# A change to a kernel

A Trainium2 kernel in Tile for eight cores. Each change is traced through the code before it is run; then its result is given, and at the end why.

## The inputs

From the reference program:

~~~python
D_MODEL = 2048
BATCH = 1
SEQ = 256
DEPTH = 1
GRID_W = 64
HEAD_DIM = 128
N_Q_HEADS = 16
N_KV_HEADS = 4
Q_BLOCK = 128
ROPE_THETA = 10000.0
ROPE_AXIS_DIM = HEAD_DIM // 2
HGRN_HEADS = D_MODEL // 128
HGRN_EXPAND = 128
HGRN_HEAD_V = D_MODEL // HGRN_HEADS
HGRN_CHUNK = 64
D_FF = 4 * D_MODEL
PLE_DIM = 256
EPS = 1e-6
ATTN_Q = N_Q_HEADS * HEAD_DIM
ATTN_KV = N_KV_HEADS * HEAD_DIM
HGRN_K = HGRN_HEADS * HGRN_EXPAND
HGRN_V = HGRN_HEADS * HGRN_HEAD_V
IN_SPLITS = (ATTN_Q, ATTN_KV, ATTN_KV, HGRN_K, HGRN_K, HGRN_K, HGRN_V, HGRN_V, D_MODEL, D_MODEL)
D_IN = ATTN_Q + 2 * ATTN_KV + 3 * HGRN_K + 2 * HGRN_V + 2 * D_MODEL
kernel_name = "hybrid_gqa_axialrope_hgrn2_bidir_gated_merge"
_drawn_inputs = setup_float32
def setup_float32(seed: int = 0) -> dict:
    key = jax.random.key(0)
    ks = jax.random.split(key, 20)
    f32 = jnp.float32
    nrm = lambda k, shape, scale: jax.random.normal(k, shape, f32) * scale
    gain = lambda k, shape: 1.0 + 0.05 * jax.random.normal(k, shape, f32)
    return {
        "x": jax.random.normal(ks[0], (BATCH, SEQ, D_MODEL), f32),
        "p": jax.random.normal(ks[1], (DEPTH, BATCH, SEQ, PLE_DIM), f32),
        "g_mix": gain(ks[2], (DEPTH, D_MODEL)),
        "w_in": nrm(ks[3], (DEPTH, D_MODEL, D_IN), D_MODEL ** -0.5),
        "g_q": gain(ks[4], (DEPTH, HEAD_DIM)),
        "g_k": gain(ks[5], (DEPTH, HEAD_DIM)),
        "w_o_attn": nrm(ks[6], (DEPTH, ATTN_Q, D_MODEL), ATTN_Q ** -0.5),
        "hgrn_lb": nrm(ks[7], (DEPTH + 1, 2, HGRN_K), 0.5),
        "g_hgrn": gain(ks[8], (DEPTH, HGRN_HEAD_V)),
        "w_o_hgrn": nrm(ks[9], (DEPTH, HGRN_V, D_MODEL), HGRN_V ** -0.5),
        "w_out": nrm(ks[10], (DEPTH, D_MODEL, D_MODEL), D_MODEL ** -0.5),
        "g_mlp": gain(ks[11], (DEPTH, D_MODEL)),
        "w_up": nrm(ks[12], (DEPTH, D_MODEL, D_FF), D_MODEL ** -0.5),
        "w_down": nrm(ks[13], (DEPTH, D_FF, D_MODEL), D_FF ** -0.5),
        "g_ple": gain(ks[14], (DEPTH, D_MODEL)),
        "w_ple_gate": nrm(ks[15], (DEPTH, D_MODEL, D_MODEL), D_MODEL ** -0.5),
        "w_ple": nrm(ks[16], (DEPTH, PLE_DIM, D_MODEL), PLE_DIM ** -0.5),
        "g_final": gain(ks[17], (D_MODEL,)),
    }
def setup_float32(seed=0):
    import zlib
    import numpy as np
    out = dict(_drawn_inputs(seed))
    spreads = {}
    factors = {'g_q': 8.0, 'g_k': 8.0, 'hgrn_lb': 3.826, 'g_hgrn': 3.318, 'g_ple': 26.018}
    for name, (base, spread) in spreads.items():
        noise = np.random.default_rng([zlib.crc32(name.encode()), seed]).standard_normal(out[name].shape)
        drawn = base * np.exp(spread * noise) if base else spread * noise
        out[name] = __import__('jax').numpy.asarray(drawn.astype(out[name].dtype))
    for name, factor in factors.items():
        out[name] = (out[name] * factor).astype(out[name].dtype)
    return out
def setup_inputs():
    return {k: jnp.asarray(v).astype(jnp.bfloat16) for k, v in setup_float32(0).items()}
~~~

## The kernel

This version passes the check below. Parts that the changes do not touch are left out, as marked.

~~~python
import ml_dtypes
import numpy as np
import concourse.bass as bass
from concourse import mybir
BF = mybir.dt.bfloat16
F32 = mybir.dt.float32
AF = mybir.ActivationFunctionType
ALU = mybir.AluOpType
AX = mybir.AxisListType
S = 256
D = 2048
KT = D // 128
EPS = 1e-6
GRID_W = 64
THETA = 10000.0
GATE_FLOOR = -10.0
SIG_FLOOR = -40.0
OFF = dict(q=0, k=2048, v=2560, qr=3072, ff=5120, fb=7168, i=9216, g=11264, ga=13312, gr=15360)
def input_shard_spec():
    a = ("core_a", "core_b", "hbm")
    return {
        "w_o_attn": (None, None, a),
# ... lines 23 to 25 left out
        "w_down": (None, None, a),
        "w_ple_gate": (None, None, a),
        "w_ple": (None, None, a),
        "hgrn_lb": (None, None, a),
# ... lines 30 to 33 left out
def rope_consts():
    t = np.arange(S)
    inv = THETA ** (-np.arange(0, 64, 2, dtype=np.float32) / 64.0)
    ar = (t // GRID_W)[:, None].astype(np.float32) * inv[None, :]
    ac = (t % GRID_W)[:, None].astype(np.float32) * inv[None, :]
    c = np.concatenate([np.cos(ar), np.cos(ar), np.cos(ac), np.cos(ac)], axis=1)
    s = np.concatenate([-np.sin(ar), np.sin(ar), -np.sin(ac), np.sin(ac)], axis=1)
    cs = np.stack([c, s], axis=1).reshape(2, 128, 2, 128).transpose(1, 0, 2, 3)
    return np.ascontiguousarray(cs.astype(np.float32)).reshape(128, 512)
LEVELS = (64, 32, 16, 8)
def mask_consts():
    m = np.zeros((128, 6, 128), dtype=np.float32)
    s = np.arange(128)[:, None]
    t = np.arange(128)[None, :]
    for n, b in enumerate(LEVELS):
        m[:, n, :] = ((s // (2 * b)) == (t // (2 * b))) & ((s // b) != (t // b))
    same = (s // 8) == (t // 8)
    m[:, 4, :] = same & (s <= t)
    m[:, 5, :] = same & (s >= t)
    return m.reshape(128, 768).astype(ml_dtypes.bfloat16)
def kernel(tc, ins, outs):
    nc = tc.nc
    out = outs[0]
    G = [list(range(8))]
# ... lines 58 to 61 left out
    with (
        tc.sbuf_pool(name="const", bufs=1) as cp,
        tc.sbuf_pool(name="wts", bufs=8) as wp,
        tc.sbuf_pool(name="rem", bufs=1) as rp,
        tc.sbuf_pool(name="loc", bufs=1) as lp,
        tc.psum_pool(name="mm", bufs=6) as pp,
        tc.psum_pool(name="sm", bufs=2) as sp,
    ):
# ... lines 70 to 72 left out
        def mm_tile(name):
            return pp.tile([128, 512], F32, name=name, tag="mm")
        def sm_tile(name, shape=(128, 512), dt=F32):
            return sp.tile(list(shape), dt, name=name, tag="sm")
        E = mybir.EngineType
        ALL = {E.PE, E.Activation, E.DVE, E.Pool, E.SP}
        def tt(eng, o, a, b, op):
            eng.tensor_tensor(o, a, b, op)
        oa_all = rp.tile([128, 8, 512], BF, name="oa_all")
        oh_all = rp.tile([128, 8, 512], BF, name="oh_all")
        mx_all = [rp.tile([128, 8, 256], BF, name=f"mx_all{b}") for b in range(2)]
        x1_all = [rp.tile([128, 8, 256], BF, name=f"x1_all{b}") for b in range(2)]
        kv_all = mx_all[0]
        x2_all = x1_all
        fin_all = [rp.tile([128, 8, 256], BF, name=f"fin_all{b}") for b in range(2)]
        fs_all = [rp.tile([128, 8, 2], F32, name=f"fs_all{b}") for b in range(2)]
        u_all = [
            [t[:, :, 256 * b:256 * b + 256] for t in (oa_all, oh_all) for b in range(2)],
            [t[:] for t in mx_all + fin_all],
        ]
        ss_all = [rp.tile([8, 128], F32, name=f"ss_all{b}") for b in range(2)]
        ss_all2 = [rp.tile([8, 128], F32, name=f"ss_allb{b}") for b in range(2)]
        shared = [oa_all, oh_all] + mx_all + x1_all + fin_all + fs_all + ss_all + ss_all2
        win = ins["w_in"][0].rearrange("(k p) n -> p k n", p=128)
        with (
            tc.collective(replica_groups=G, shared_outs=[t[:] for t in shared], sems=28) as cc,
            tc.manual_schedule(engines=ALL),
        ):
            sem_i = [0]
            def bcast(dst, src, pattern="R p f -> S p R f", mode="repeat"):
                s = cc.sems[sem_i[0]]
                sem_i[0] += 1
                inc = cc.remote_dma_broadcast_einops(dst, src, remote_sem=s, **{mode: pattern})
                trig = cc.last_trigger
                cc.wait_inc(s, inc, acquire=[dst])
                return trig
            hT = wp.tile([128, KT, S], BF, name="hT", tag="w")
            nc.vector.memset(hT[:, 0, 0:1], 0.0)
            nc.scalar.preload_act_table_set("natural_log_exp_and_others")
            ident = cp.tile([128, 128], BF, name="ident")
            nc.scalar.dma_start(out=ident[:], in_=c_ident[:, :])
            x_sb = [lp.tile([128, D], BF, name=f"x{i}", tag="t4k", bufs=5) for i in range(2)]
            for i in range(2):
                nc.sync.dma_start(out=x_sb[i][:], in_=ins["x"][0, 128 * i:128 * i + 128, :])
            graw = cp.tile([32, 128], BF, name="graw")
# ... lines 118 to 120 left out
            identf = cp.tile([128, 128], F32, name="identf")
            def w_cols(name, off, parts=1):
                w = wp.tile([128, KT, 256], BF, name=name, tag="w")
                n = KT // parts
                for c in range(parts):
                    nc.sync.dma_start(out=w[:, n * c:n * c + n, :], in_=win[:, n * c:n * c + n, bass.ds(pid * 256 + off, 256)])
                return w
            w_ff = w_cols("w_ff", OFF["ff"], 2)
            w_fb = w_cols("w_fb", OFF["fb"])
            rope = lp.tile([128, 2, 2, 128], F32, name="rope", tag="t2k", bufs=6)
            nc.sync.dma_start(out=rope[:].rearrange("p a b c -> p (a b c)"), in_=c_rope[:, :])
            gqk = cp.tile([128, 2, 128], BF, name="gqk")
            nc.sync.dma_start(out=gqk[:, 0, :], in_=ins["g_q"][0].partition_broadcast(128))
            nc.sync.dma_start(out=gqk[:, 1, :], in_=ins["g_k"][0].partition_broadcast(128))
            par = cp.tile([128, 3], F32, name="par")
            nc.sync.dma_start(out=par[:, 0:1], in_=c_par[bass.ds(pid, 1), :].rearrange("o p -> p o"))
            w_kv = wp.tile([128, KT, 128], BF, name="w_kv", tag="w")
# ... lines 138 to 142 left out
            graw2 = cp.tile([32, 128], BF, name="graw2")
# ... lines 144 to 147 left out
            mask = cp.tile([128, 6, 128], BF, name="mask")
            nc.sync.dma_start(out=mask[:].rearrange("p a b -> p (a b)"), in_=c_mask[:, :])
            p_sb = cp.tile([128, 2, 256], BF, name="p_sb")
            nc.sync.dma_start(out=p_sb[:], in_=ins["p"][0, 0].rearrange("(i t) c -> t i c", t=128))
            wple = cp.tile([128, 2, 256], BF, name="wple")
            nc.sync.dma_start(out=wple[:], in_=ins["w_ple"][0].rearrange("(k p) n -> p k n", p=128))
            xown = cp.tile([128, 2, 256], BF, name="xown")
# ... lines 155 to 158 left out
            gfin = cp.tile([128, 256], BF, name="gfin")
# ... lines 160 to 162 left out
            def after(d, trig):
                if trig is not None:
                    tc.add_manual_dep(
                        d.ins, trig.ins.name,
                        mybir.DependencyInfo(mybir.DependencyClass.Sync, mybir.DependencyReason.DATA), reason="load order",
                    )
            def w_full(name, key, trig=None, parts=2):
                w = wp.tile([128, KT, 256], BF, name=name, tag="w")
                n = KT // parts
                v = ins[key][0].rearrange("(k p) n -> p k n", p=128)
                for c in range(parts):
                    after(nc.sync.dma_start(out=w[:, n * c:n * c + n, :], in_=v[:, n * c:n * c + n, :]), trig)
                return w
            w_up, w_dn = [], []
            def load_up(c, trigs):
                w = wp.tile([128, KT, 256], BF, name=f"w_up{c}", tag="w")
                for h in range(2):
                    after(nc.sync.dma_start(out=w[:, 8 * h:8 * h + 8], in_=ins["w_up"][0].rearrange("(k p) n -> p k n", p=128)[:, 8 * h:8 * h + 8, 256 * c:256 * c + 256]), trigs[h])
                w_up.append(w)
            def load_up_half(w, c, h, trig):
                after(nc.sync.dma_start(out=w[:, 8 * h:8 * h + 8], in_=ins["w_up"][0].rearrange("(k p) n -> p k n", p=128)[:, 8 * h:8 * h + 8, 256 * c:256 * c + 256]), trig)
            def load_dn(c, trig=None):
                w = wp.tile([128, 2, 8, 256], BF, name=f"w_dn{c}", tag="w")
                v = ins["w_down"][0].rearrange("(r c h p) n -> p c h r n", r=8, c=4, h=2)
                for h in range(2):
                    after(nc.sync.dma_start(out=w[:, h], in_=v[:, c, h]), trig)
                w_dn.append(w)
            gT = cp.tile([128, 32], F32, name="gT")
            tps = []
            groups = ((0, 4), (4, 4), (8, 4), (12, 2), (14, 2))
            for k0, nk in groups:
                tp = pp.tile([128, 4, 256], BF, name="tp", tag="mm")
                tps.append(tp)
                for j in range(nk):
                    nc.tensor.transpose(tp[:, j, 0:128], x_sb[0][:, 128 * (k0 + j):128 * (k0 + j) + 128], ident[:])
            gps = sm_tile("gps", (128, 1024), BF)
            nc.tensor.transpose(gps[:, 0:32], graw[:], ident[0:32, 0:32])
            nc.vector.tensor_copy(gT[:], gps[:, 0:32])
            nc.vector.tensor_copy(identf[:], ident[:])
            onesc = cp.tile([128, 1], BF, name="onesc")
            nc.vector.memset(onesc[:], 1.0)
            ones8 = cp.tile([8, 128], F32, name="ones8")
            nc.vector.memset(ones8[:], 1.0)
            onesf = lp.tile([128, 128], F32, name="onesf", tag="sq", bufs=2)
            nc.vector.memset(onesf[:], 1.0)
            epsc = cp.tile([128, 1], F32, name="epsc")
            nc.vector.memset(epsc[:], EPS)
            C = lp.tile([128, 2, 2, S + 4], F32, name="C")
            nc.vector.memset(C[:, :, :, 0:1], 0.0)
            def rsqrt_mean(dst, ss, n):
                nc.scalar.activation(dst, ss, AF.Ln, scale=1.0 / n, bias=epsc[0:dst.shape[0], :])
                nc.scalar.activation(dst, dst, AF.Exp, scale=-0.5)
            st = cp.tile([128, 4, 2], F32, name="st")
            junk = lp.tile([128, D], BF, name="junk", tag="t4k", bufs=5)
            nc.scalar.activation(junk[:], x_sb[0][:], AF.Square, accum_out=st[:, 0, 0:1])
            for n, (k0, nk) in enumerate(groups):
# ... lines 219 to 221 left out
                for j in range(nk):
                    k = k0 + j
                    if n in (1, 4):
                        nc.scalar.activation(hT[:, k, :], tp[:, j, :], AF.Copy, scale=gT[:, k:k + 1])
                    else:
                        nc.vector.tensor_scalar(hT[:, k, :], tp[:, j, :], gT[:, k:k + 1], None, ALU.mult)
            junk = lp.tile([128, D], BF, name="junk", tag="t4k", bufs=5)
# ... lines 229 to 234 left out
            rs, rs2, lnrs = st[:, 1], st[:, 2], st[:, 3]
            nc.scalar.activation(lnrs, rs, AF.Ln)
            diag = lp.tile([128, 2, 128], F32, name="diag", tag="t1k", bufs=2)
            for i in range(2):
# ... lines 239 to 241 left out
            lbw = cp.tile([128, 4, 4], F32, name="lbw")
# ... lines 243 to 245 left out
            nc.scalar.activation(ltmp, ltmp, AF.Exp)
            nc.scalar.activation(ltmp, ltmp, AF.Ln, bias=1.0)
            nc.scalar.activation(lb, ltmp, AF.Exp, scale=-1.0)
            nc.vector.tensor_scalar(omlb, lb, -1.0, 1.0, ALU.mult, ALU.add)
            nc.vector.tensor_scalar(nomlb, lb, 1.0, None, ALU.subtract)
            def proj_T(ps, w, j):
                for k in range(KT):
                    nc.tensor.matmul(
                        ps[:, 256 * j:256 * j + 256], lhsT=w[:, k, 128 * j:128 * j + 128], rhs=hT[:, k, :],
                        start=(k == 0), stop=(k == KT - 1),
                    )
            def proj_t(ps, o_, w, i):
                for k in range(KT):
                    nc.tensor.matmul(
                        ps[:, o_:o_ + 256], lhsT=hT[:, k, 128 * i:128 * i + 128], rhs=w[:, k, :],
                        start=(k == 0), stop=(k == KT - 1),
                    )
            def sig_chain(t):
                nc.scalar.activation(t, t, AF.Exp, scale=-1.0)
                nc.scalar.activation(t, t, AF.Ln, bias=1.0)
                nc.scalar.activation(t, t, AF.Exp, scale=-1.0)
            ropeg = cp.tile([128, 2, 2, 2, 128], F32, name="ropeg")
            for g in (1, 0):
# ... lines 269 to 275 left out
            rsB = cp.tile([128, S], F32, name="rsB")
            rsB2 = rsB[:].unsqueeze(1).to_broadcast([128, 2, S])
            ef = lp.tile([128, 2, 2, S], F32, name="ef", tag="t4k", bufs=5)
            l1 = lp.tile([128, 2, 2, S], F32, name="l1", tag="t4k", bufs=5)
            l2 = lp.tile([128, 2, 2, S], F32, name="l2", tag="t4k", bufs=5)
            kk = lp.tile([128, 2, 2, S], BF, name="kk")
            psf = [mm_tile("ps_f") for d in range(2)]
            proj_T(psf[0], w_ff, 0)
            proj_T(psf[0], w_ff, 1)
            pr_ = sm_tile("ps_rs")
            for i in range(2):
                nc.tensor.matmul(pr_[:, 128 * i:128 * i + 128], lhsT=onesf[:], rhs=diag[:, i], start=True, stop=True)
            proj_T(psf[1], w_fb, 0)
            proj_T(psf[1], w_fb, 1)
# ... lines 290 to 297 left out
            qn = lp.tile([128, 2, 3, 128], F32, name="qn", tag="t3k", bufs=2)
            qb = lp.tile([128, 2, 3, 128], F32, name="qb", tag="t3k", bufs=2)
            qsq = lp.tile([128, 128], F32, name="qsq")
            qst = lp.tile([128, 2, 3, 2], F32, name="qst")
            qkn = lp.tile([128, 2, 2, 128], BF, name="qkn")
            ps_q = [mm_tile(f"ps_q{i}") for i in range(2)]
            kvb = lp.tile([128, 2, 128], BF, name="kvb")
            kvl = lp.tile([128, 2, 2, 128], BF, name="kvl")
            def rope_sq(i, n):
                ps, c0 = (ps_q[i], 128 * n) if n < 2 else (ps_kv[i], 0)
                nc.scalar.activation(qsq[:], ps[:, c0:c0 + 128], AF.Square, accum_out=qst[:, i, n, 0:1])
            def rope_rs(i, ns):
                sl = slice(ns[0], ns[-1] + 1)
                nc.scalar.activation(qst[:, i, sl, 1], qst[:, i, sl, 0], AF.Ln, scale=rs2[:, i:i + 1], bias=epsc[:])
                nc.scalar.activation(qst[:, i, sl, 1], qst[:, i, sl, 1], AF.Exp, scale=-0.5, bias=lnrs[:, i:i + 1])
            def rope_part(i, n):
                ps, c0 = (ps_q[i], 128 * n) if n < 2 else (ps_kv[i], 0)
                nc.vector.tensor_tensor(qn[:, i, n], ps[:, c0:c0 + 128], ropeg[:, i, n // 2, 0], ALU.mult)
                for hf in range(2):
                    o_ = qb[:, i, n].rearrange("p (a h c) -> p a h c", a=2, h=2)[:, :, hf]
                    x_ = ps[:, c0:c0 + 128].rearrange("p (a h c) -> p a h c", a=2, h=2)[:, :, 1 - hf]
                    s_ = ropeg[:, i, n // 2, 1].rearrange("p (a h c) -> p a h c", a=2, h=2)[:, :, hf]
                    nc.vector.tensor_tensor(o_, x_, s_, ALU.mult)
            def kv_part(i):
                rope_sq(i, 2)
                nc.scalar.activation(qst[:, i, 2, 1:2], qst[:, i, 2, 0:1], AF.Ln, scale=rs2[:, i:i + 1], bias=epsc[:])
                nc.scalar.activation(qst[:, i, 2, 1:2], qst[:, i, 2, 1:2], AF.Exp, scale=par[:, 2:3], bias=lnrs[:, i:i + 1])
                nc.vector.tensor_scalar(kvb[:, i], qn[:, i, 2], qst[:, i, 2, 1:2], None, ALU.mult)
            def mask_kv():
                nc.vector.tensor_scalar(par[:, 1:2], par[:, 0:1], -1.0, 1.0, ALU.mult, ALU.add)
                nc.vector.tensor_scalar(par[:, 2:3], par[:, 1:2], -0.5, None, ALU.mult)
                nc.vector.tensor_scalar(ropeg[:, :, 1, 0], ropeg[:, :, 1, 0], par[:, 1:2], par[:, 0:1], ALU.mult, ALU.add)
                nc.vector.tensor_scalar(ropeg[:, :, 1, 1], ropeg[:, :, 1, 1], par[:, 1:2], None, ALU.mult)
            def scan(d):
                for h in range(2):
                    nc.vector.tensor_tensor_scan(C[:, d, h, 1:S + 1], l2[:, d, h], l1[:, d, h], 0.0, ALU.add, ALU.subtract)
            for d in range(2):
# ... lines 335 to 338 left out
                else:
                    scan(0)
                nc.scalar.activation(ef[:, d], ef[:, d], AF.Exp, scale=-1.0)
                nc.scalar.activation(l1[:, d], ef[:, d], AF.Ln, bias=1.0)
                for h in range(2):
                    nc.scalar.activation(l2[:, d, h], ef[:, d, h], AF.Ln, bias=1.0, scale=lb[:, 2 * d + h:2 * d + h + 1])
            qt, kt_, larg = {}, {}, {}
            def lev_args(eng, b, ds=(0, 1)):
                npair = S // (2 * b)
                if b not in larg:
                    larg[b] = lp.tile([128, 2, 2, S], F32, name="lev_a", tag="t4k", bufs=5)
                arg = larg[b]
                for d in ds:
                    for h in range(2):
                        def half(shift, f):
                            v = C[:, d, h, shift:shift + S].rearrange("p (n f b) -> p n f b", f=2, b=b)
                            return v[:, :, f]
                        ref = C[:, d, h, 0:S].rearrange("p (n f b) -> p n f b", f=2, b=b)[:, :, 1, 0:1].to_broadcast([128, npair, b])
                        def dst(qk, f):
                            return arg[:, qk, h].rearrange("p (n f b) -> p n f b", f=2, b=b)[:, :, f]
                        if d == 0:
# ... lines 360 to 364 left out
            def lev_exp(b):
                e = lp.tile([128, 2, 2, S], BF, name="lev_e", tag="t2k", bufs=6)
                nc.scalar.activation(e[:], larg[b][:], AF.Exp)
                return e
            def lev_mult(b, e, eng=nc.vector):
                qt[b] = lp.tile([128, 2, S], BF, name=f"qt{b}")
                kt_[b] = lp.tile([128, 2, S], BF, name=f"kt{b}")
                eng.tensor_tensor(qt[b][:], qq[:], e[:, 0], ALU.mult)
                for h in range(2):
                    for f in range(2):
                        v = lambda ap: ap.rearrange("p (n f b) -> p n f b", f=2, b=b)[:, :, f]
                        eng.tensor_tensor(v(kt_[b][:, h]), v(kk[:, f, h]), v(e[:, 1, h]), ALU.mult)
            def leaf_args(eng):
                lf = lp.tile([128, 2, 2, S], F32, name="lf", tag="t4k", bufs=5)
                for d in range(2):
                    for h in range(2):
# ... lines 381 to 386 left out
                        else:
                            tt(eng, o_, r, v, ALU.subtract)
                return lf
            lev_args(nc.gpsimd, 128, (0,))
            lev_args(nc.gpsimd, 64, (0,))
# ... lines 392 to 395 left out
            for i in range(2):
                kv_part(i)
            bcast(kv_all[:], kvb[:].rearrange("p i d -> p (i d)"))
            lev_args(nc.gpsimd, 128, (1,))
            lev_args(nc.gpsimd, 64, (1,))
            nc.scalar.activation(ef[:], l1[:], AF.Exp, scale=-1.0)
            for d in range(2):
                for h in range(2):
# ... lines 404 to 408 left out
            qx = lp.tile([128, 2, S], F32, name="qx", tag="t2k", bufs=6)
            qe = lp.tile([128, 2, S], F32, name="qe", tag="t2k", bufs=6)
# ... lines 411 to 416 left out
            for i in range(2):
# ... lines 418 to 423 left out
                if i == 0:
                    qq = lp.tile([128, 2, S], BF, name="qq")
                    nc.vector.tensor_tensor(qq[:], qx[:], qe[:], ALU.mult)
                    lep = lp.tile([128, 2, 2, S], BF, name="lev_e", tag="t2k", bufs=6)
                    nc.scalar.activation(lep[:], lf[:], AF.Exp)
                    lem = lp.tile([128, 2, 2, S], BF, name="lev_e", tag="t2k", bufs=6)
                    nc.scalar.activation(lem[:], lf[:], AF.Exp, scale=-1.0)
            lq = lp.tile([128, 2, 2, S], BF, name="lq", tag="t2k", bufs=6)
            lk = lp.tile([128, 2, 2, S], BF, name="lk", tag="t2k", bufs=6)
# ... lines 433 to 441 left out
            vv = lp.tile([128, 2, 256], BF, name="vv")
            gx = lp.tile([128, 2, 256], F32, name="gx")
            ge = lp.tile([128, 2, 256], F32, name="ge", tag="t4k", bufs=5)
# ... lines 445 to 447 left out
            qkT = lp.tile([128, 3, S], BF, name="qkT")
            tp = sm_tile("tpq", (128, 1024), BF)
            for n in range(3):
                for i in range(2):
# ... lines 452 to 455 left out
            for i in range(2):
                nc.scalar.activation(vv[:, i], ps_i[i][:, 0:256], AF.Copy, scale=rs[:, i:i + 1])
            ps_g = [mm_tile(f"ps_g{i}") for i in range(2)]
            proj_t(ps_g[0], 0, w_g, 0)
            pr = lp.tile([128, 2, 2, S], BF, name="pr", tag="t2k", bufs=6)
            mxs = lp.tile([128, 2, 2, 2], F32, name="mxs")
            for h in range(2):
                ps = mm_tile("ps_s")
                for i in range(2):
                    nc.tensor.matmul(ps[:, 256 * i:256 * i + 256], lhsT=qkT[:, h, 128 * i:128 * i + 128], rhs=qkT[:, 2, :], start=True, stop=True)
                nc.vector.tensor_reduce(mxs[:, h, 0], ps[:].rearrange("p (i k) -> p i k", i=2), axis=AX.X, op=ALU.max, negate=False)
                nc.vector.tensor_tensor(mxs[:, h, 0], mxs[:, h, 0], qst[:, :, h, 1], ALU.mult)
                for i in range(2):
                    nc.scalar.activation(
                        pr[:, h, i], ps[:, 256 * i:256 * i + 256], AF.Exp, bias=mxs[:, h, 0, i:i + 1], scale=qst[:, i, h, 0:1],
                        accum_out=mxs[:, h, 1, i:i + 1],
                    )
# ... lines 473 to 484 left out
            gT2 = cp.tile([128, 32], F32, name="gT2")
            gps = sm_tile("gps2", (128, 1024), BF)
            nc.tensor.transpose(gps[:, 0:32], graw2[:], ident[0:32, 0:32])
            nc.vector.tensor_copy(gT2[:], gps[:, 0:32])
            gs = lp.tile([128, 2, 2, S], F32, name="gs")
            def gate_evac(n, j, src):
                nc.vector.tensor_tensor(gs[:, n, j], src, rsB[:], ALU.mult)
                nc.vector.tensor_scalar(gs[:, n, j], gs[:, n, j], SIG_FLOOR, None, ALU.max)
            ps_ga = mm_tile("ps_ga")
            proj_T(ps_ga, w_ga, 0)
            prT = lp.tile([128, 2, 2, S], BF, name="prT", tag="t2k", bufs=6)
            o_at = cp.tile([128, 2, S], BF, name="o_at")
            for h in range(2):
                tp = sm_tile("tpp", (128, 1024), BF)
                for kt in range(2):
                    for i in range(2):
# ... lines 501 to 511 left out
            g_oa = nc.scalar.activation(o_at[:].rearrange("p h t -> p (h t)"), pso[:], AF.Copy)
            w_oa = w_full("w_oa", "w_o_attn")
            w_oh = w_full("w_oh", "w_o_hgrn")
            bcast(oa_all[:], o_at[:].rearrange("p h t -> p (h t)"))
            w_ot = w_full("w_ot", "w_out")
            load_up(0, (g_oa, g_oa))
            sig_chain(ge[:])
            nc.gpsimd.tensor_tensor(gx[:], gx[:], ge[:], ALU.mult)
            cross = lp.tile([128, 2, 2, 128], BF, name="cross", tag="t1k", bufs=2)
            ps = mm_tile("ps_x")
            for h in range(2):
                for i in range(2):
                    nc.tensor.matmul(
                        ps[:, 256 * h + 128 * i:256 * h + 128 * i + 128],
                        lhsT=kt_[128][:, h, 128 * (1 - i):128 * (1 - i) + 128], rhs=qt[128][:, h, 128 * i:128 * i + 128],
                        start=True, stop=True,
                    )
            nc.scalar.activation(cross[:].rearrange("p h i t -> p (h i t)"), ps[:], AF.Copy)
            scm = [lp.tile([128, 2, 6, 128], BF, name=f"scm{i}", tag="t3k", bufs=2) for i in range(2)]
            for i in range(2):
                for h in range(2):
                    sl = slice(128 * i, 128 * i + 128)
                    ps = mm_tile("ps_l")
                    for n, b in enumerate(LEVELS):
                        nc.tensor.matmul(ps[:, 128 * n:128 * n + 128], lhsT=kt_[b][:, h, sl], rhs=qt[b][:, h, sl], start=True, stop=True)
                    nc.vector.tensor_tensor(scm[i][:, h, 0:4].rearrange("p n t -> p (n t)"), ps[:], mask[:, 0:4].rearrange("p n t -> p (n t)"), ALU.mult)
                ps = mm_tile("ps_lf")
                for h in range(2):
                    for d in range(2):
                        nc.tensor.matmul(ps[:, 256 * h + 128 * d:256 * h + 128 * d + 128], lhsT=lk[:, d, h, sl], rhs=lq[:, d, h, sl], start=True, stop=True)
                nc.vector.tensor_tensor(
                    scm[i][:, :, 4:6], ps[:].rearrange("p (h n t) -> p h n t", h=2, n=2),
# ... lines 544 to 546 left out
            def proj_gr(j):
                for k in range(KT):
                    nc.tensor.matmul(ps_gr[j][:, 0:256], lhsT=w_gr[:, k, 128 * j:128 * j + 128], rhs=hT[:, k, :], start=(k == 0), stop=(k == KT - 1))
            proj_gr(0)
            on = lp.tile([128, 2, 2, 128], BF, name="on", tag="t1k", bufs=2)
            ost = lp.tile([128, 2, 2, 2], F32, name="ost")
            o_hg = cp.tile([128, 2, S], BF, name="o_hg")
            for i in range(2):
                ps = mm_tile("ps_o")
                for h in range(2):
                    o_ = ps[:, 128 * h:128 * h + 128]
                    nc.tensor.matmul(o_, lhsT=cross[:, h, i], rhs=vv[:, 1 - i, 128 * h:128 * h + 128], start=True, stop=False)
                    for n in range(6):
                        nc.tensor.matmul(o_, lhsT=scm[i][:, h, n], rhs=vv[:, i, 128 * h:128 * h + 128], start=False, stop=(n == 5))
                for h in range(2):
                    nc.scalar.activation(qsq[:], ps[:, 128 * h:128 * h + 128], AF.Square, accum_out=ost[:, i, h, 0:1])
# ... lines 563 to 567 left out
            ya = [mm_tile(f"ps_ya{b}") for b in range(2)]
            def y_proj(ps, c0, w, src, b, j):
                for k in range(KT):
                    r, hh = divmod(k, 2)
                    nc.tensor.matmul(
                        ps[:, c0:c0 + 128], lhsT=w[:, k, 128 * j:128 * j + 128],
                        rhs=src[:, r, 256 * hh + 128 * b:256 * hh + 128 * b + 128],
                        start=(k == 0), stop=(k == KT - 1),
                    )
            y_proj(ya[0], 0, w_oa, oa_all, 0, 0)
            y_proj(ya[0], 128, w_oa, oa_all, 0, 1)
            tp = sm_tile("tpo", (128, 1024), BF)
            for h in range(2):
                for i in range(2):
                    nc.tensor.transpose(tp[:, 256 * h + 128 * i:256 * h + 128 * i + 128], on[:, i, h], ident[:])
            g_oh = nc.vector.tensor_scalar(o_hg[:].rearrange("p h t -> p (h t)"), tp[:, 0:512], gT2[:, 4:5], None, ALU.mult)
            bcast(oh_all[:], o_hg[:].rearrange("p h t -> p (h t)"))
            load_up(1, (g_oh, g_oh))
            tpe = sm_tile("tpe", (128, 1024), BF)
            for k in range(2):
                for i in range(2):
# ... lines 589 to 594 left out
            pT = cp.tile([128, 2, S], BF, name="pT")
            pw = cp.tile([128, 2, 256], F32, name="pw")
            nc.vector.tensor_copy(pT[:].rearrange("p k t -> p (k t)"), tpe[:, 0:512])
            y_proj(ya[1], 0, w_oa, oa_all, 1, 0)
            y_proj(ya[1], 128, w_oa, oa_all, 1, 1)
            proj_gr(1)
            gate_evac(1, 1, ps_gr[1][:, 0:256])
            sig_chain(gs[:, 1, 1])
            x1 = [lp.tile([128, 2, 128], F32, name=f"x1_{b}") for b in range(2)]
            x1g = [cp.tile([128, 2, 128], BF, name=f"x1g{b}") for b in range(2)]
            mixd = [cp.tile([128, 2, 128], BF, name=f"mixd{b}") for b in range(2)]
            for b in range(2):
                tb = slice(128 * b, 128 * b + 128)
                ma = lp.tile([128, 2, 128], F32, name="ma", tag="t2k", bufs=6)
                nc.vector.tensor_tensor(ma[:], ya[b][:, 0:256].rearrange("p (j t) -> p j t", j=2), gs[:, 0, :, tb], ALU.mult)
                for j in range(2):
                    yh = mm_tile("ps_yh")
                    y_proj(yh, 0, w_oh, oh_all, b, j)
                    mb = lp.tile([128, 128], F32, name="mb", tag="t2k", bufs=6)
                    nc.vector.tensor_tensor(mb[:], yh[:, 0:128], gs[:, 1, j, tb], ALU.mult)
                    g_mx = nc.vector.tensor_tensor(mixd[b][:, j], mb[:], ma[:, j], ALU.add)
                bcast(mx_all[b][:], mixd[b][:].rearrange("p j t -> p (j t)"))
            w_up.append(wp.tile([128, KT, 256], BF, name="w_up2", tag="w"))
            load_up_half(w_up[2], 2, 0, g_mx)
            ps = mm_tile("ps_pw")
            for i in range(2):
                for k in range(2):
                    nc.tensor.matmul(ps[:, 256 * i:256 * i + 256], lhsT=pT[:, k, 128 * i:128 * i + 128], rhs=wple[:, k], start=(k == 0), stop=(k == 1))
            nc.scalar.activation(pw[:].rearrange("p i c -> p (i c)"), ps[:], AF.Copy)
            ssl = [cp.tile([1, 128], F32, name=f"ssl{b}", tag="ssl", bufs=2) for b in range(2)]
            ssl2 = [cp.tile([1, 128], F32, name=f"sslb{b}", tag="ssl", bufs=2) for b in range(2)]
            sq = {}
            def sumsq_sq(key, src):
                sq[key] = lp.tile([128, 2, 128], BF, name="sq", tag="sq", bufs=2)
                nc.scalar.activation(sq[key][:], src, AF.Square)
            def sumsq_send(key, loc, dst):
                pq = sm_tile("pq")
                for j in range(2):
                    nc.tensor.matmul(pq[0:1, 0:128], lhsT=onesc[:], rhs=sq[key][:, j], start=(j == 0), stop=(j == 1))
                nc.vector.tensor_copy(loc[:], pq[0:1, 0:128])
                bcast(dst[:], loc[:], "R p f -> S (R p) f")
            def sumsq_recv(dst, src, power):
                pq = sm_tile("pq2")
                nc.tensor.matmul(pq[:, 0:128], lhsT=ones8[:], rhs=src[:], start=True, stop=True)
                nc.scalar.activation(dst, pq[:, 0:128], AF.Ln, scale=1.0 / D, bias=epsc[:])
                nc.scalar.activation(dst, dst, AF.Exp, scale=power)
            for b in range(2):
                for j in range(2):
                    ps = mm_tile("ps_x1")
                    o_ = ps[:, 0:128]
                    nc.tensor.matmul(o_, lhsT=xown[:, b, 128 * j:128 * j + 128], rhs=ident[:], start=True, stop=False)
                    for k in range(KT):
                        r, hh = divmod(k, 2)
                        nc.tensor.matmul(o_, lhsT=w_ot[:, k, 128 * j:128 * j + 128], rhs=mx_all[b][:, r, 128 * hh:128 * hh + 128], start=False, stop=(k == KT - 1))
                    g_x1 = nc.vector.tensor_scalar(x1g[b][:, j], o_, gT2[:, j:j + 1], None, ALU.mult)
                    nc.scalar.activation(x1[b][:, j], o_, AF.Copy)
                bcast(x1_all[b][:], x1g[b][:].rearrange("p j t -> p (j t)"))
                if b == 0:
                    load_up_half(w_up[2], 2, 1, g_x1)
                    load_up(3, (g_x1, g_x1))
                sumsq_sq(b, x1[b][:])
            for c in range(4):
                load_dn(c, g_x1)
            r2 = [lp.tile([128, 128], F32, name=f"r2{b}") for b in range(2)]
            x2 = [lp.tile([128, 2, 128], F32, name=f"x2_{b}") for b in range(2)]
            x1h = [lp.tile([128, 2, 128], F32, name=f"x1h{b}") for b in range(2)]
            x2g = [cp.tile([128, 2, 128], BF, name=f"x2g{b}") for b in range(2)]
            fs = [cp.tile([128, 256], BF, name=f"fs{b}") for b in range(2)]
            fss = [cp.tile([128, 2], F32, name=f"fss{b}") for b in range(2)]
            r3 = [cp.tile([128, 1], F32, name=f"r3{b}") for b in range(2)]
            def up(b, hook=None):
                u = lp.tile([128, 8, 128], BF, name="u", tag="t2k", bufs=6)
                for c2 in range(4):
                    ps = mm_tile("ps_u")
                    for c in range(2):
                        for k in range(KT):
                            r, hh = divmod(k, 2)
                            nc.tensor.matmul(
                                ps[:, 128 * c:128 * c + 128], lhsT=w_up[c2][:, k, 128 * c:128 * c + 128],
                                rhs=x1_all[b][:, r, 128 * hh:128 * hh + 128], start=(k == 0), stop=(k == KT - 1),
                            )
                    if hook and c2 == 0:
                        hook()
                    ur = lp.tile([128, 256], F32, name="ur", tag="t1k", bufs=2)
                    nc.scalar.activation(ur[:], ps[:, 0:256], AF.Relu)
                    g_u = nc.vector.tensor_tensor(u[:, 2 * c2:2 * c2 + 2].rearrange("p c t -> p (c t)"), ps[:, 0:256], ur[:], ALU.mult)
                    bcast(u_all[b][c2], u[:, 2 * c2:2 * c2 + 2].rearrange("p c t -> p (c t)"))
                return g_u
            def x1_half(b):
                for j in range(2):
                    nc.vector.tensor_scalar(x1h[b][:, j], x1[b][:, j], gT2[:, 2 + j:3 + j], None, ALU.mult)
            tx = {}
            def x2_send(b, ps, js):
                for j in js:
                    tx[b, j] = lp.tile([128, 128], F32, name="tx", tag="tx", bufs=2)
                    nc.vector.tensor_tensor(tx[b, j][:], ps[j][:, 0:128], r2[b][:], ALU.mult)
                    nc.vector.scalar_tensor_tensor(x2g[b][:, j], tx[b, j][:], gT2[:, 2 + j:3 + j], x1h[b][:, j], ALU.mult, ALU.add)
                lo, hi = 128 * js[0], 128 * js[-1] + 128
                bcast(x2_all[b][:, :, lo:hi], x2g[b][:].rearrange("p j t -> p (j t)")[:, lo:hi])
            def x2_keep(b):
                for j in range(2):
                    nc.vector.tensor_tensor(x2[b][:, j], tx[b, j][:], x1[b][:, j], ALU.add)
            def r3_recv(b):
                pq = sm_tile("pq3")
                nc.tensor.matmul(pq[:, 0:1], lhsT=ss_all2[b][:], rhs=ones8[:, 0:1], start=True, stop=True)
                nc.scalar.activation(r3[b][:], pq[:, 0:1], AF.Ln, scale=1.0 / D, bias=epsc[:])
                nc.scalar.activation(r3[b][:], r3[b][:], AF.Exp, scale=-0.5)
            def z_mm(ps, b, hh):
                for r in range(8):
                    nc.tensor.matmul(
                        ps[:, 0:256], lhsT=x2_all[b][:, r, 128 * hh:128 * hh + 128], rhs=w_pg[:, 2 * r + hh, :],
                        start=(hh == 0 and r == 0), stop=(hh == 1 and r == 7),
                    )
            def x2_tok(b):
                ps = mm_tile("ps_x2t")
                for j in range(2):
                    nc.tensor.transpose(ps[:, 128 * j:128 * j + 128], x2[b][:, j], identf[:])
                return ps
            def z_sig(ps, b, parts):
                z = lp.tile([128, 256], F32, name="z", tag="t1k", bufs=2)
                n = 256 // parts
                sl = [slice(n * c, n * c + n) for c in range(parts)]
                for c in sl:
                    nc.vector.tensor_scalar(z[:, c], ps[:, c], r3[b][:], SIG_FLOOR, ALU.mult, ALU.max)
                for c in sl:
                    nc.scalar.activation(z[:, c], z[:, c], AF.Exp, scale=-1.0)
                for c in sl:
                    nc.scalar.activation(z[:, c], z[:, c], AF.Ln, bias=1.0)
                for c in sl:
                    nc.scalar.activation(z[:, c], z[:, c], AF.Exp, scale=-1.0)
                return z
            def fin_send(z, xt, b):
                fq = lp.tile([128, 256], BF, name="fq", tag="sq", bufs=2)
                sl = [slice(128 * c, 128 * c + 128) for c in range(2)]
                for c in sl:
                    nc.vector.tensor_tensor(z[:, c], z[:, c], pw[:, b, c], ALU.mult)
                for n, c in enumerate(sl):
                    nc.vector.tensor_tensor(z[:, c], z[:, c], xt[:, c], ALU.add)
                    nc.scalar.activation(fq[:, c], z[:, c], AF.Square, accum_out=fss[b][:, n:n + 1])
            def fin_bcast(z, b):
                nc.vector.tensor_tensor(fs[b][:], z[:], gfin[:], ALU.mult)
                bcast(fs_all[b][:], fss[b][:])
                bcast(fin_all[b][:], fs[b][:])
            def final(b):
                r4 = lp.tile([128, 2], F32, name="r4", tag="r4", bufs=2)
                nc.vector.tensor_reduce(r4[:, 0:1], fs_all[b][:], axis=AX.XY, op=ALU.add)
                rsqrt_mean(r4[:, 1:2], r4[:, 0:1], D)
                ot = lp.tile([128, 8, 256], BF, name="ot", tag="t4k", bufs=5)
                for hf in range(2):
                    nc.vector.tensor_scalar(ot[:, 4 * hf:4 * hf + 4], fin_all[b][:, 4 * hf:4 * hf + 4], r4[:, 1:2], None, ALU.mult)
                    q = nc.scalar if hf else nc.sync
                    q.dma_start(out=out[0, 128 * b:128 * b + 128, 1024 * hf:1024 * hf + 1024], in_=ot[:, 4 * hf:4 * hf + 4].rearrange("p r f -> p (r f)"))
            def send_ss():
                sumsq_send(0, ssl[0], ss_all[0])
                sumsq_send(1, ssl[1], ss_all[1])
            up(0, send_ss)
            x1_half(0)
            x1_half(1)
            g_u1 = up(1)
            w_pg = w_full("w_pg", "w_ple_gate", g_u1)
            sumsq_recv(r2[0][:], ss_all[0], -1.0)
            sumsq_recv(r2[1][:], ss_all[1], -1.0)
            def dn_mm(ps, b, c, js):
                for h in range(2):
                    for r in range(8):
                        for j in js:
                            nc.tensor.matmul(
                                ps[j][:, 0:128], lhsT=w_dn[c][:, h, r, 128 * j:128 * j + 128],
                                rhs=u_all[b][c][:, r, 128 * h:128 * h + 128],
                                start=(c == 0 and h == 0 and r == 0), stop=(c == 3 and h == 1 and r == 7),
                            )
            ps_d = [mm_tile("ps_d") for j in range(2)]
# ... lines 767 to 772 left out
            for c in range(3):
                dn_mm(ps_d, 1, c, (0, 1))
                if c == 1:
                    sumsq_send(2, ssl2[0], ss_all2[0])
                    xt0 = x2_tok(0)
            for j in range(2):
                dn_mm(ps_d, 1, 3, (j,))
                x2_send(1, ps_d, (j,))
            x2_keep(1)
            sumsq_sq(3, x2[1][:])
            ps_z0 = mm_tile("ps_z0")
            z_mm(ps_z0, 0, 0)
            r3_recv(0)
            z_mm(ps_z0, 0, 1)
            sumsq_send(3, ssl2[1], ss_all2[1])
            z0 = z_sig(ps_z0, 0, 1)
            xt1 = x2_tok(1)
            ps_z1 = mm_tile("ps_z1")
            z_mm(ps_z1, 1, 0)
            fin_send(z0, xt0, 0)
            for r in range(8):
                if r == 4:
                    r3_recv(1)
                nc.tensor.matmul(
                    ps_z1[:, 0:256], lhsT=x2_all[1][:, r, 128:256], rhs=w_pg[:, 2 * r + 1, :], start=False, stop=(r == 7),
                )
            z1 = z_sig(ps_z1, 1, 2)
            fin_bcast(z0, 0)
            fin_send(z1, xt1, 1)
            fin_bcast(z1, 1)
            final(0)
            final(1)
~~~

## The check

Each version is built for the chip and then run in the instruction-level simulator with its race detector on. The run must end, and the outputs must be finite and agree with the reference within bounds. A version can fail by a data race, a semaphore race, a deadlock, NaN or inf, wrong values, a read of memory that it has not written, or a refusal by the build. The simulator fills memory that was never written with NaN and refuses most reads of bytes that still belong to an earlier tile. Tile gives a tile its slot at its first write; tiles of one tag take their slots in the order in which the code first writes them, while other ready work may be reordered; a deadlock over slots is found when the kernel is built.

## Change 1, to the kernel above

~~~diff
--- before.py
+++ after.py
@@ -90,9 +90,9 @@
             [t[:, :, 256 * b:256 * b + 256] for t in (oa_all, oh_all) for b in range(2)],
             [t[:] for t in mx_all + fin_all],
         ]
-        ss_all = [rp.tile([8, 128], F32, name=f"ss_all{b}") for b in range(2)]
+        ss_all = rp.tile([8, 256], F32, name="ss_all")
         ss_all2 = [rp.tile([8, 128], F32, name=f"ss_allb{b}") for b in range(2)]
-        shared = [oa_all, oh_all] + mx_all + x1_all + fin_all + fs_all + ss_all + ss_all2
+        shared = [oa_all, oh_all] + mx_all + x1_all + fin_all + fs_all + [ss_all] + ss_all2
         win = ins["w_in"][0].rearrange("(k p) n -> p k n", p=128)
         with (
             tc.collective(replica_groups=G, shared_outs=[t[:] for t in shared], sems=28) as cc,
@@ -621,7 +621,7 @@
                 for k in range(2):
                     nc.tensor.matmul(ps[:, 256 * i:256 * i + 256], lhsT=pT[:, k, 128 * i:128 * i + 128], rhs=wple[:, k], start=(k == 0), stop=(k == 1))
             nc.scalar.activation(pw[:].rearrange("p i c -> p (i c)"), ps[:], AF.Copy)
-            ssl = [cp.tile([1, 128], F32, name=f"ssl{b}", tag="ssl", bufs=2) for b in range(2)]
+            ssl = cp.tile([1, 256], F32, name="ssl")
             ssl2 = [cp.tile([1, 128], F32, name=f"sslb{b}", tag="ssl", bufs=2) for b in range(2)]
             sq = {}
             def sumsq_sq(key, src):
@@ -635,8 +635,8 @@
                 bcast(dst[:], loc[:], "R p f -> S (R p) f")
             def sumsq_recv(dst, src, power):
                 pq = sm_tile("pq2")
-                nc.tensor.matmul(pq[:, 0:128], lhsT=ones8[:], rhs=src[:], start=True, stop=True)
-                nc.scalar.activation(dst, pq[:, 0:128], AF.Ln, scale=1.0 / D, bias=epsc[:])
+                nc.tensor.matmul(pq[:, 0:256], lhsT=ones8[:], rhs=src[:], start=True, stop=True)
+                nc.scalar.activation(dst, pq[:, 0:256], AF.Ln, scale=1.0 / D, bias=epsc[:])
                 nc.scalar.activation(dst, dst, AF.Exp, scale=power)
             for b in range(2):
                 for j in range(2):
@@ -653,16 +653,15 @@
                     load_up_half(w_up[2], 2, 1, g_x1)
                     load_up(3, (g_x1, g_x1))
                 sumsq_sq(b, x1[b][:])
-            for c in range(4):
-                load_dn(c, g_x1)
-            r2 = [lp.tile([128, 128], F32, name=f"r2{b}") for b in range(2)]
+            load_dn(0, g_x1)
+            r2 = lp.tile([128, 256], F32, name="r2")
             x2 = [lp.tile([128, 2, 128], F32, name=f"x2_{b}") for b in range(2)]
             x1h = [lp.tile([128, 2, 128], F32, name=f"x1h{b}") for b in range(2)]
             x2g = [cp.tile([128, 2, 128], BF, name=f"x2g{b}") for b in range(2)]
             fs = [cp.tile([128, 256], BF, name=f"fs{b}") for b in range(2)]
             fss = [cp.tile([128, 2], F32, name=f"fss{b}") for b in range(2)]
             r3 = [cp.tile([128, 1], F32, name=f"r3{b}") for b in range(2)]
-            def up(b, hook=None):
+            def up(b, hook=None, loads=False):
                 u = lp.tile([128, 8, 128], BF, name="u", tag="t2k", bufs=6)
                 for c2 in range(4):
                     ps = mm_tile("ps_u")
@@ -679,17 +678,20 @@
                     nc.scalar.activation(ur[:], ps[:, 0:256], AF.Relu)
                     g_u = nc.vector.tensor_tensor(u[:, 2 * c2:2 * c2 + 2].rearrange("p c t -> p (c t)"), ps[:, 0:256], ur[:], ALU.mult)
                     bcast(u_all[b][c2], u[:, 2 * c2:2 * c2 + 2].rearrange("p c t -> p (c t)"))
-                return g_u
+                    if loads and c2 < 3:
+                        load_dn(c2 + 1, g_u)
             def x1_half(b):
                 for j in range(2):
                     nc.vector.tensor_scalar(x1h[b][:, j], x1[b][:, j], gT2[:, 2 + j:3 + j], None, ALU.mult)
-            tx = {}
+            tx, wg = {}, []
             def x2_send(b, ps, js):
                 for j in js:
                     tx[b, j] = lp.tile([128, 128], F32, name="tx", tag="tx", bufs=2)
-                    nc.vector.tensor_tensor(tx[b, j][:], ps[j][:, 0:128], r2[b][:], ALU.mult)
+                    g_d = nc.vector.tensor_tensor(tx[b, j][:], ps[j][:, 0:128], r2[:, 128 * b:128 * b + 128], ALU.mult)
                     nc.vector.scalar_tensor_tensor(x2g[b][:, j], tx[b, j][:], gT2[:, 2 + j:3 + j], x1h[b][:, j], ALU.mult, ALU.add)
                 lo, hi = 128 * js[0], 128 * js[-1] + 128
+                if b == 0:
+                    wg.append(w_full("w_pg", "w_ple_gate", g_d))
                 bcast(x2_all[b][:, :, lo:hi], x2g[b][:].rearrange("p j t -> p (j t)")[:, lo:hi])
             def x2_keep(b):
                 for j in range(2):
@@ -699,10 +701,12 @@
                 nc.tensor.matmul(pq[:, 0:1], lhsT=ss_all2[b][:], rhs=ones8[:, 0:1], start=True, stop=True)
                 nc.scalar.activation(r3[b][:], pq[:, 0:1], AF.Ln, scale=1.0 / D, bias=epsc[:])
                 nc.scalar.activation(r3[b][:], r3[b][:], AF.Exp, scale=-0.5)
-            def z_mm(ps, b, hh):
+            def z_mm(ps, b, hh, hook=None):
                 for r in range(8):
+                    if hook and r == 4:
+                        hook()
                     nc.tensor.matmul(
-                        ps[:, 0:256], lhsT=x2_all[b][:, r, 128 * hh:128 * hh + 128], rhs=w_pg[:, 2 * r + hh, :],
+                        ps[:, 0:256], lhsT=x2_all[b][:, r, 128 * hh:128 * hh + 128], rhs=wg[0][:, 2 * r + hh, :],
                         start=(hh == 0 and r == 0), stop=(hh == 1 and r == 7),
                     )
             def x2_tok(b):
@@ -745,15 +749,17 @@
                     q = nc.scalar if hf else nc.sync
                     q.dma_start(out=out[0, 128 * b:128 * b + 128, 1024 * hf:1024 * hf + 1024], in_=ot[:, 4 * hf:4 * hf + 4].rearrange("p r f -> p (r f)"))
             def send_ss():
-                sumsq_send(0, ssl[0], ss_all[0])
-                sumsq_send(1, ssl[1], ss_all[1])
-            up(0, send_ss)
+                pq = sm_tile("pq")
+                for b in range(2):
+                    for j in range(2):
+                        nc.tensor.matmul(pq[0:1, 128 * b:128 * b + 128], lhsT=onesc[:], rhs=sq[b][:, j], start=(j == 0), stop=(j == 1))
+                nc.vector.tensor_copy(ssl[:], pq[0:1, 0:256])
+                bcast(ss_all[:], ssl[:], "R p f -> S (R p) f")
+            up(0, send_ss, True)
             x1_half(0)
             x1_half(1)
-            g_u1 = up(1)
-            w_pg = w_full("w_pg", "w_ple_gate", g_u1)
-            sumsq_recv(r2[0][:], ss_all[0], -1.0)
-            sumsq_recv(r2[1][:], ss_all[1], -1.0)
+            up(1)
+            sumsq_recv(r2[:], ss_all, -1.0)
             def dn_mm(ps, b, c, js):
                 for h in range(2):
                     for r in range(8):
@@ -783,21 +789,16 @@
             ps_z0 = mm_tile("ps_z0")
             z_mm(ps_z0, 0, 0)
             r3_recv(0)
-            z_mm(ps_z0, 0, 1)
-            sumsq_send(3, ssl2[1], ss_all2[1])
+            z_mm(ps_z0, 0, 1, lambda: sumsq_send(3, ssl2[1], ss_all2[1]))
             z0 = z_sig(ps_z0, 0, 1)
-            xt1 = x2_tok(1)
             ps_z1 = mm_tile("ps_z1")
             z_mm(ps_z1, 1, 0)
+            xt1 = x2_tok(1)
+            r3_recv(1)
+            z_mm(ps_z1, 1, 1)
             fin_send(z0, xt0, 0)
-            for r in range(8):
-                if r == 4:
-                    r3_recv(1)
-                nc.tensor.matmul(
-                    ps_z1[:, 0:256], lhsT=x2_all[1][:, r, 128:256], rhs=w_pg[:, 2 * r + 1, :], start=False, stop=(r == 7),
-                )
+            fin_bcast(z0, 0)
             z1 = z_sig(ps_z1, 1, 2)
-            fin_bcast(z0, 0)
             fin_send(z1, xt1, 1)
             fin_bcast(z1, 1)
             final(0)
~~~

### Trace

1. The hunks, in order.
 - `ss_all` becomes one [8, 256] F32 tile, 1024 bytes per partition, and `shared` is adjusted.
 - `ssl` becomes one untagged [1, 256] tile. `ssl2` keeps `tag="ssl", bufs=2`.
 - `sumsq_recv` widens to 256 columns.
 - Only `load_dn(0, g_x1)` stays early, and `r2` is one [128, 256] tile.
 - `up` issues `load_dn(c2 + 1, g_u)` and no longer returns `g_u`.
 - `x2_send` loads `w_pg` when `b == 0`, into the list `wg`.
 - `z_mm` gets a hook at r == 4 and reads `wg[0]`.
 - `send_ss` uses one `pq` and one broadcast.
 - The tail is reordered: `x2_tok(1)`, `r3_recv(1)`, `fin_send(z0, ...)`, and `fin_bcast(z0, 0)` before `z_sig(ps_z1, ...)`.

2. `send_ss`, PSUM. For b=0 the columns are 0:128, j=0 start and j=1 stop; for b=1 they are 128:256. Does the start at b=1 spoil b=0? The Trainium skill's PSUM page says a first matmul clears written bits over the bank and leaves data alone. The b=0 group has already ended and nothing accumulates on it again. `tensor_copy(ssl[:], pq[0:1, 0:256])` reads 256 written fp32 values from one bank. Closed.

3. Broadcast and receive. The pattern `"R p f -> S (R p) f"` maps [1, 256] from eight ranks to [8, 256]. `sumsq_recv` multiplies `ones8` [8, 128] with `ss_all` [8, 256], so the output is [128, 256], 1024 bytes of a 2048-byte bank. Both operands are F32 in SBUF on partitions 0 to 7. `r2[:]` has the same shape, is written after `up(1)`, and is read as `r2[:, 128 * b:128 * b + 128]`, so b=0 takes 0:128 and b=1 takes 128:256, matching the column order in `send_ss`.

4. Semaphores. The visible broadcasts now are kv 1, oa 1, oh 1, mx 2, x1 2, ss 1, u 8, ss2 2, fin 4, x2(1) 2 and x2(0) in lines 767 to 772. Each takes a new index of 28, and the change removes one. No index is shared or exceeded by this change.

5. `ssl` tags. The default tag comes from the tile's name, so could the untagged `ssl` fall into tag "ssl" beside `ssl2`? If the two are separate, `ssl2` has two slots for two tiles. If they share, the first writes run ssl, ssl2[0], ssl2[1], and each earlier tile is freed when its broadcast has read it. With two slots or even one, no later tile is needed for an earlier one's release. Whether the builder objects to differing `bufs` on one tag is not shown, so a residue of risk remains. Growth is about 1 KiB and the total cannot be formed.

6. Weight slots, tag "w", 8 slots. The order of first writes is ..., w_oa, w_oh, w_ot, up0, up1, up2, up3, dn0, dn1, dn2, dn3, pg. That order is unchanged. dn1 needs the slot of hT or w_gr, both last read in `proj_gr(1)`, which precedes `up(0)` on the PE. dn2 and dn3 take w_oh and w_ot, also finished. pg takes up0, whose last reader is `up(1)` at c2=0, before any `dn_mm`.

7. Could the sync queue block? In `up(0)` at c2=0, `load_dn(1, g_u)` waits for the DVE multiply of c2=0, which needs up0 and `x1_all[0]`, both earlier. c2=1 loads dn2, c2=2 loads dn3, and c2=3 loads nothing. The `w_dn` indices become 0, 1, 2, 3 in order. The pg load waits for `g_d`, the last `tx` of `x2_send(0)`, which depends on dn matmuls and `r2` and never on pg. No cycle appears.

8. `wg[0]` before `z_mm`. `x2_send(0, ...)` lies in the left-out lines 767 to 772; the printed `x2_tok(0)` and `sumsq_send(2, ...)` need its `tx` chain before them. So `wg` has an entry when `z_mm(ps_z0, 0, 0)` is traced. A removed `g_u1` has no printed reader left.

9. The hook in `z_mm(ps_z0, 0, 1, ...)`. At r=4 the `pq` matmul starts a group in an sm bank while `ps_z0` is open in an mm bank, so the bit clear does not reach `ps_z0`. Its input sq[3] comes from ACT after `x2_keep(1)`. The sm slot it needs was held by an older `pq`, freed by a DVE copy that is already behind.

10. `ps_z1` group. `z_mm(ps_z1, 1, 0)` starts at hh=0, r=0; `z_mm(ps_z1, 1, 1)` uses start False and stops at r=7. Operands equal those of the removed loop: columns 128:256 and weight 2r+1. `xt1` now takes its mm slot after `ps_z1`. Six slots hold d10, d11, xt0, z0 and these two, with the b=0 `ps_d` pair already consumed.

11. The moved `fin_bcast(z0, 0)`. It writes `fin_all[0]` on every core, and `u_all[1]` is `mx_all + fin_all`, so `fin_all[0]` is `u_all[1][2]`, read in `dn_mm(ps_d, 1, 2, ...)`. Could a fast core overwrite it on a slow one? Previously the DVE product `fs` came after `z_sig(ps_z1, ...)`, which needs `x2_all[1]` from every core. That order is gone. `z0` itself needs `x2_all[0]` and `ss_all2[0]`; the later of them, `ss_all2[0]`, a slow core sends after c=1, before its c=2 read. So `fs[0]` can be ready too early.

12. What else holds that broadcast? `fin_bcast` issues `bcast(fs_all[b][:], fss[b][:])` first. `fss[0]` comes from the ACT Square in `fin_send(z0, ...)`, which now stands after `r3_recv(1)`. The skill's PSUM page calls the ScalarE queue strict FIFO, so Square comes after the Ln of `pq3`, which needs `ss_all2[1]` from all eight cores. A slow core sends that only after sq[3], from x2[1], from `ps_d` of c=3; PE matmuls complete in program order, so its c=2 read is done. If broadcasts are triggered from one queue in code order, the `fin_all` trigger follows the `fs_all` trigger and its wait. The queue used by the broadcast helper is not printed, so this closes on that premise.

13. Other reused remote buffers. `x2_all` over `x1_all`: sending x2(0) needs every core's u(0) with c2=3, after all reads of `x1_all[0]`; x2(1) likewise. `fin_all[1]` is sent after z1, which needs all of `x2_all[1]`. These orders do not move.

14. Tail cycles. `r3_recv(1)` on PE waits for `ss_all2[1]`, sent by the hook earlier on each core's PE stream. z0 and z1 occupy the two t1k slots; fq0 takes sq[2]'s slot, already read by `sumsq_send(2, ...)`. Nothing waits on its own successor.

15. Weighing. No certain fault was found. The riskiest access is the earlier remote write into `fin_all[0]`; `r3_recv(1)` ahead of `fin_send(z0, xt0, 0)`, with `bcast(fs_all...)` ahead of `bcast(fin_all...)`, closes it. A data race there is the leading alternative, then a refusal over the "ssl" tag. The forecast is a pass.

Verdict before the run: it passes the check (chance of passing: 75 in 100).

### Result

The version was refused by the build.

~~~text
AssertionError: In a pool, same tags must have the same bufs, align_bytes and offset, but bufs 2 != 1 or align_bytes 32 != 32 or offset None != None for ssl
~~~

## Trying a fix

Step 5 raised this. The untagged `ssl` takes its name as tag with the `const` pool's bufs, the message's 1; `ssl2` asks for 2. The other two pairs agree. Dropping `bufs=2` from `ssl2` makes them match without adding space; a separate tag would add 1024 bytes per partition.

~~~diff
--- before.py
+++ after.py
@@ -623,5 +623,5 @@
             nc.scalar.activation(pw[:].rearrange("p i c -> p (i c)"), ps[:], AF.Copy)
             ssl = cp.tile([1, 256], F32, name="ssl")
-            ssl2 = [cp.tile([1, 128], F32, name=f"sslb{b}", tag="ssl", bufs=2) for b in range(2)]
+            ssl2 = [cp.tile([1, 128], F32, name=f"sslb{b}", tag="ssl", bufs=1) for b in range(2)]
             sq = {}
             def sumsq_sq(key, src):
~~~

Both declarations now ask for one buffer. The slot is 1024 bytes, what two 512-byte slots took before the change. The new risk is a wait: `ssl2[0]` waits for the `ssl` broadcast and `ssl2[1]` for that of `ssl2[0]`; neither broadcast needs the later tile. The refusal may have hidden a race on `fin_all[0]`, which step 12 closes only on a premise about the trigger queue. A pass is likelier than not. Chance of passing: 75 in 100.

The patched version passed the check.

The run confirms that equal counts end the refusal and that one slot serves `ssl`, `ssl2[0]` and `ssl2[1]` without deadlock; on a chip the patched version was not run. The patch cures the fault for the check but adds more order than needed: each `ssl2` tile now waits for the broadcast of the tile before it, which gives up the two slots of `ssl2`. Writing `tag="ssl", bufs=2` on `ssl`, or giving it its own tag, would keep them for 1024 more bytes per partition.

## Why change 1 failed

The rule that decides is in the message itself: within one pool, equal tags must have equal bufs, alignment and offset. In this kernel a tile given no `tag` takes its name as its tag, and one given no `bufs` takes the pool's count. Before the change both lists were written with `tag="ssl", bufs=2`, so the name of the tile played no part and the pool's count was never used for that tag.

On a chip. The build refuses this version, so no program exists and nothing reaches a chip.

The trace in hindsight. Step 5 met the fault and passed over it. It asked whether the untagged `ssl` could "fall into tag "ssl" beside `ssl2`", then reasoned only about slot release, and left "Whether the builder objects to differing `bufs` on one tag is not shown". Both counts were printed, in `tc.sbuf_pool(name="const", bufs=1)` and on the line of `ssl2`, and the default tag was known to come from the name. Step 15 then ranked this below a race, and its "No certain fault was found" and its forecast of a pass were false. What step 5 said of release with a single slot holds: the patched version has just that.

The race feared in step 11 is closed in step 12 only on a premise about an unprinted trigger queue. The patched version has the same order, and its run showed no race, though it does not show which queue holds the broadcast. Step 4's list omits nothing decisive: 1 + 1 + 1 + 2 + 2 + 1 + 8 + 2 + 4 + 2 makes 24 before the broadcasts of x2(0).

Step 6's order of "w" slots and step 7's queue order are the same in the patched version, whose build and run found no deadlock.

To carry over. When a change adds a tile or alters its name, `tag`, `bufs`, alignment or offset, work out the tag and the values it ends up with, defaults included. Compare the values with those of every other tile in that pool that has the same tag, whether written or by default.
